# A change to a kernel

A Trainium2 kernel in Tile. Each change is traced through the code before it is run; then its result is given, and at the end why.

## The inputs

From the reference program:

~~~python
D_MODEL = 1024
BATCH = 1
SEQ = 1024
DEPTH = 1
DEC_BATCH = 8
DEC_SEQ = 1
PAST_LEN = 2048
PAGE_SIZE = 128
MIX_WIDTH = 2 * D_MODEL
SSD_WIDTH = MIX_WIDTH // 2
SSD_HEAD_DIM = 64
SSD_HEADS = SSD_WIDTH // SSD_HEAD_DIM
SSD_GROUPS = 4
SSD_HEADS_PER_GROUP = SSD_HEADS // SSD_GROUPS
SSD_STATE = 128
SSD_CHUNK = 128
CONV_W = 4
CONV_DIM = SSD_WIDTH + 2 * SSD_GROUPS * SSD_STATE
ATT_WIDTH = MIX_WIDTH // 4
ATT_HEAD_DIM = 64
ATT_HEADS = ATT_WIDTH // ATT_HEAD_DIM
DILATED_PAIRS = ((128, 1), (512, 4), (2048, 16))
MAX_WINDOW = 2048
ATT_BLOCK = 128
ROPE_THETA = 500000.0
ROPE_DIM = ATT_HEAD_DIM // 4
MEM_LEN = 256
CROSS_WIDTH = MIX_WIDTH // 4
CROSS_HEADS = 4
CROSS_HEAD_DIM = CROSS_WIDTH // CROSS_HEADS
NORM_EPS = 1e-6
N_IN = 2 * SSD_WIDTH + 2 * SSD_GROUPS * SSD_STATE + SSD_HEADS + 4 * ATT_WIDTH + 2 * CROSS_WIDTH
kernel_name = 'hymba_ssd_dilated_swa_memxattn_step'
F32 = jnp.float32
~~~

The reference program's inputs, by name, type and shape:

~~~text
x_prompt: float32 [1, 1024, 1024]
x_sample: float32 [8, 1, 1024]
mem_prompt: float32 [1, 256, 1024]
cache_win_k: float32 [1, 8, 2048, 8, 64]
cache_win_v: float32 [1, 8, 2048, 8, 64]
cache_mem_k: float32 [1, 8, 256, 4, 128]
cache_mem_v: float32 [1, 8, 256, 4, 128]
state_conv: float32 [1, 8, 3, 2048]
state_ssm: float32 [1, 8, 16, 64, 128]
pos_sample: int32 [8, 1]
ln_g: float32 [1, 1024]
w_in: float32 [1, 1024, 6160]
conv_w: float32 [1, 4, 2048]
conv_b: float32 [1, 2048]
dt_bias: float32 [1, 16]
a_log: float32 [1, 16]
d_skip: float32 [1, 16]
ssd_norm_g: float32 [1, 1024]
mem_norm_g: float32 [1, 1024]
w_mem_kv: float32 [1, 1024, 1024]
w_out: float32 [1, 2048, 1024]
final_norm_g: float32 [1024]
~~~

## The kernel

This version passes the check below. Parts that the changes do not touch are left out, as marked.

~~~python
import math
from collections import deque
from contextlib import ExitStack
import numpy as np
import concourse.bass as bass
import concourse.tile as tile
from concourse import mybir
from concourse._compat import with_exitstack
F32 = mybir.dt.float32
F32R = mybir.dt.float32r
I32 = mybir.dt.int32
AF = mybir.ActivationFunctionType
ALU = mybir.AluOpType
AX = mybir.AxisListType
PSUM = bass.MemoryType.PSUM
DRAM = bass.MemoryType.DRAM
P = 128
D = 1024
S = 1024
NB = 8
NT = S // P
KT = D // P
TOK = S + NB
CH = TOK // 3
EPS = 1e-6
BIG = 1.0e30
HUGE = 3.0e38
C_Z, C_X, C_B, C_C, C_DT = 0, 1024, 2048, 2560, 3072
C_Q, C_K, C_V, C_GA, C_QC, C_GC = 3088, 3600, 4112, 4624, 5136, 5648
@with_exitstack
def hybrid_step(ctx: ExitStack, tc: tile.TileContext, i, o):
    nc = tc.nc
    PE, ACT, DVE, POOL, SP = nc.tensor, nc.scalar, nc.vector, nc.gpsimd, nc.sync
    const = ctx.enter_context(tc.tile_pool(name="const", bufs=1))
    dram = ctx.enter_context(tc.tile_pool(name="dram", bufs=1, space=DRAM))
    phase = {}
    def psum_phase(name, **bufs):
        if phase:
            phase["guard"].__exit__(None, None, None)
        phase["guard"] = tc.tile_pool(name="psum" + name, bufs=1, space=PSUM, reuse_waits="tile")
        phase["pool"], phase["bufs"] = phase["guard"].__enter__(), bufs
    def bank(tag, name):
        return phase["pool"].tile([P, 512], F32, tag=tag, name=name, bufs=phase["bufs"][tag])
    psum_phase("A", acc=2, sc=2, tp=2, o=2)
    def load(name, shape, dt=F32, src=None, pool=const):
        t = pool.tile(shape, dt, tag=name, name=name)
        late(SP.dma_start(t, i[name] if src is None else src))
        return t
    hold = []
    def late(ins):
        if hold:
            after(hold[0], ins)
    def as32(ap):
        return ap.bitcast(F32)
    def split(h, l, src, hi=ACT, lo=POOL, mid=None):
        if hi is ACT:
            ACT.copy(h, src)
        else:
            hi.tensor_copy(h, src)
        lo.tensor_tensor(l, src, as32(h), op=ALU.subtract)
    ident = const.tile([P, P], F32, tag="ident", name="ident")
    identr = const.tile([P, P], F32R, tag="identr", name="identr")
    nhalf = const.tile([P, 1], F32, tag="nhalf", name="nhalf")
    POOL.memset(nhalf, -0.5)
    def rstd(out, ss, n, scale, eps):
        POOL.tensor_scalar(out, ss, scale, eps, op0=ALU.mult, op1=ALU.add)
        POOL.tensor_tensor(out, out, nhalf[:n], op=ALU.pow)
    guards = {}
    def open_pool(name, side="left"):
        guards[name] = tc.tile_pool(name=name, bufs=1, side=side, reuse_waits="tile")
        return guards[name].__enter__()
    def close_pool(*names):
        for name in names:
            guards.pop(name).__exit__(None, None, None)
# ... lines 75 to 77 left out
    def add(name, prepare, work, bar=False):
        fill.append([name, prepare, work, None, bar])
    def spend(ns):
        now[0] += ns
        for b in list(background):
            if now[0] >= b[0]:
                wait = next(b[1], None)
                if wait is None:
                    background.remove(b)
                else:
                    b[0] = now[0] + wait
    def ahead(most=2):
        for n, x in enumerate(list(fill)[:most]):
            if x[3] is None and not (n and fill[0][4] and fill[0][0] != "weights"):
                x[3] = (x[1](),)
    def step():
        while item or fill:
            if not item:
                ahead()
                x = fill.popleft()
                item.append((x[0], x[2](*x[3])))
            ns = next(item[0][1], None)
            if ns is not None:
                spend(ns)
                return ns
            finished.add(item.pop()[0])
        return 0
    def until(name):
        while name not in finished:
            if not step():
                assert name in finished, name
    def drain():
        while step():
            pass
    def drive(main, ratio):
        owed = 0.0
        for ns in main:
            owed += -ns if ns < 0 else ns * ratio
            if ns > 0:
                spend(ns)
            while owed > 0:
                ns = step()
                if not ns:
                    owed = 0.0
                owed -= ns
    def later(ns, work):
        background.append([now[0] + ns, work])
    def settle():
        while background:
            b = min(background)
            now[0] = max(now[0], b[0])
            spend(0)
    def product():
        return next(x for x in reversed(nc.cur_bb.bb.instructions) if x.engine == mybir.EngineType.PE)
    def after(product, ins):
        sync = mybir.DependencyInfo(mybir.DependencyClass.Sync, mybir.DependencyReason.DATA)
        tc.add_manual_dep(ins.ins, product.name, sync, reason="pace")
    small = ctx.enter_context(tc.tile_pool(name="small", bufs=1))
    sm_ = lambda shape, tag: small.tile(shape, F32, tag=tag, name=tag)
# ... lines 137 to 139 left out
    cat_d = dram.tile([2, NT, P, 8, P], F32, tag="cat_d", name="cat_d")
    z_d = dram.tile([8, P, S], F32, tag="z_d", name="z_d")
    w2_ = open_pool("w2", "right")
    hp_ = open_pool("hpool", "right")
    hTh = hp_.tile([P, KT, TOK], F32R, tag="hTh", name="hTh")
    hTl = hp_.tile([P, KT, TOK], F32R, tag="hTl", name="hTl")
# ... lines 146 to 149 left out
    def wpiece(name, src, n, start=None):
        if name in ("k3", "v2", "v3"):
            raw = xp_.tile([P, D], F32, tag="x", name="raw_" + name, bufs=2).rearrange("p (k n) -> p k n", k=2)
        elif name in ("q2", "q3"):
            raw = xp_.tile([P, 4, 512], F32, tag="mth" if name == "q2" else "mtl", name="raw_" + name)[:, :2]
        else:
            raw = wp_.tile([P, 2, 512], F32, tag="raw", name="raw_" + name, bufs=2)
# ... lines 157 to 160 left out
        h = wp_.tile([P, 2, 512], F32R, tag="wh", name="wh_" + name, bufs=5)
        l = wp_.tile([P, 2, 512], F32R, tag="wl", name="wl_" + name, bufs=5)
        split(h[:, :, :n], l[:, :, :n], raw[:, :, :n], lo=DVE)
        return h, l
    def wslot(name, cols, start=None, pieces=range(4)):
        out = []
        for j in pieces:
            off, src = 0, []
            for c0, n in cols:
                src.append((i["w_in"][256 * j:256 * j + 256, c0:c0 + n], off))
                off += n
            out.append(wpiece(f"{name}{j}", src, off, start))
        return out
    def tok_major(ps, slot, xh, xl, n=512, middle=None):
        for kt in range(KT):
            if kt == KT // 2 and middle:
                middle()
            wh, wl = (t[:, kt % 2, :n] for t in slot[kt // 2])
            PE.matmul(ps, lhsT=xh(kt), rhs=wh, start=(kt == 0), stop=False)
            PE.matmul(ps, lhsT=xh(kt), rhs=wl, start=False, stop=(kt == KT - 1 and not xl))
            if xl:
                PE.matmul(ps, lhsT=xl(kt), rhs=wh, start=False, stop=(kt == KT - 1))
            spend(640.0 if xl else 427.0)
    low = [DVE]
    def fslot(name, c0, n=P, w=None, start=None):
        raw = w2_.tile([P, KT, P], F32, tag="fraw", name="raw_" + name, bufs=2)[:, :, :n]
        load = SP.dma_start(raw, (i["w_in"] if w is None else w)[:, c0:c0 + n].rearrange("(k p) n -> p k n", p=P))
        if start:
            after(start, load)
        h = w2_.tile([P, KT, P], F32R, tag="fwh", name="wh_" + name, bufs=2)[:, :, :n]
        l = w2_.tile([P, KT, P], F32R, tag="fwl", name="wl_" + name, bufs=2)[:, :, :n]
        split(h, l, raw, lo=low[0])
        return h, l
    q_d = dram.tile([S, 512], F32, tag="q_d", name="q_d")
    def gain(name, pool):
        t = pool.tile([P, D], F32, tag="gain", name=name)
        SP.dma_start(t, i[name].unsqueeze(0).to_broadcast([P, D]))
        return t
    def norm_T(pool, name, src, n, g, dh, dl):
        x = pool.tile([P, D], F32, tag="x", name="x_" + name, bufs=2)[:n]
        SP.dma_start(x, src)
        sq = pool.tile([P, D], F32, tag="xsq", name="xsq_" + name)[:n]
        ss = pool.tile([P, 1], F32, tag="ss", name="ss_" + name, bufs=2)[:n]
        ACT.activation(sq, x, AF.Square, accum_out=ss)
        rs = pool.tile([P, 1], F32, tag="rs", name="rs_" + name, bufs=2)[:n]
# ... lines 206 to 216 left out
    def gain_of(name):
        def get():
            if name not in gains:
                gains[name] = gain(name, xp_)
            return gains[name]
        return get
    norms = {}
    def norm_start(T):
        if T in range(NT + 1):
            cs = slice(T * P, T * P + P) if T < NT else slice(S, TOK)
            src = i["x_prompt"][cs] if T < NT else i["x_sample"]
            high, low = (hTh[:, :, cs], hTl[:, :, cs]) if T < NT else (hTs[:, :, :NB], hTs[:, :, NB:])
            norms[T] = norm_T(xp_, f"{T}", src, cs.stop - cs.start, gain_of("ln_g"), high, low)
        elif T in ("m0", "m1"):
            ms = slice(int(T[1]) * P, int(T[1]) * P + P)
            norms[T] = norm_T(xp_, T, i["mem_prompt"][ms], P, gain_of("mem_norm_g"), mth[:, :, ms], mtl[:, :, ms])
        if T in norms:
            next(norms[T])
    def norm_end(T):
        for _ in norms.pop(T, ()):
            pass
    hTs = xc_.tile([P, KT, 2 * NB], F32R, tag="hTs", name="hTs")
# ... lines 239 to 241 left out
    slot = wslot("q", [(C_Q, 512)], pieces=range(2))
# ... lines 243 to 246 left out
    def rope(out, x, n, c, s, eng):
        t = xp_.tile([P, 4, 8, 8], F32, tag="ropet", name="ropet")[:n]
        cb, sb = (v.unsqueeze(1).to_broadcast([n, 8, 8]) for v in (c, s))
        x1, x2 = x[:, :, 0:8], x[:, :, 8:16]
        eng.tensor_tensor(t[:, 0], x1, cb, op=ALU.mult)
        eng.tensor_tensor(t[:, 1], x2, sb, op=ALU.mult)
        eng.tensor_tensor(t[:, 2], x2, cb, op=ALU.mult)
        eng.tensor_tensor(t[:, 3], x1, sb, op=ALU.mult)
        eng.tensor_tensor(out[:, :, 0:8], t[:, 0], t[:, 1], op=ALU.subtract)
        eng.tensor_tensor(out[:, :, 8:16], t[:, 2], t[:, 3], op=ALU.add)
    def feature_tile(name, c0, done, m=P):
        def work(wh, wl):
            for c in range(3):
                ps = bank("acc", f"{name}_{c}")[:m, :CH]
                cs = slice(c * CH, (c + 1) * CH)
                for kt in range(KT):
                    PE.matmul(ps, lhsT=wh[:, kt], rhs=hTh[:, kt, cs], start=(kt == 0), stop=False)
                    PE.matmul(ps, lhsT=wl[:, kt], rhs=hTh[:, kt, cs], start=False, stop=False)
                    PE.matmul(ps, lhsT=wh[:, kt], rhs=hTl[:, kt, cs], start=False, stop=(kt == KT - 1))
                    if kt == KT - 1:
                        done(ps, c, cs)
                    yield 437.0
        add(name, lambda: fslot(name, c0, m), lambda slot: work(*slot))
    def gate(acc, key, kt, gs, name):
        def done(ps, c, cs):
            t = gp_.tile([P, CH], F32, tag="gt", name=f"gt_{name}{c}", bufs=2)
            g = gp_.tile([P, CH], F32, tag="gg", name=f"gg_{name}{c}", bufs=3)
            ACT.activation(t, ps, AF.Tanh, scale=0.5)
            DVE.scalar_tensor_tensor(g, t, 1.0, ps, op0=ALU.add, op1=ALU.mult)
            n = min(cs.stop, S) - cs.start
            assert key in finished, key
            a = acc[kt % 4]
            v = a[:, cs.start:cs.start + n]
            POOL.tensor_tensor(v, v, g[:, :n], op=ALU.mult)
            if n < CH:
                POOL.tensor_scalar(gs, g[:, n:], 0.5, None, op0=ALU.mult)
                SP.dma_start(cat_d[0, :, :, kt].rearrange("t p n -> p t n"), a.rearrange("p (t n) -> p t n", n=P))
        return done
    def z_tile(f):
        zs_ = []
        def done(ps, c, cs):
            if c == 0:
                zs_.append(gp_.tile([P, S], F32, tag="z", name=f"z{f}"))
            z = zs_[0]
            t = gp_.tile([P, CH], F32, tag="gt", name=f"tz{f}{c}", bufs=2)
            ACT.activation(t, ps, AF.Tanh, scale=0.5)
            n = min(cs.stop, S) - cs.start
            DVE.scalar_tensor_tensor(z[:, cs.start:cs.start + n], t[:, :n], 1.0, ps[:, :n], op0=ALU.add, op1=ALU.mult)
            if n < CH:
                DVE.scalar_tensor_tensor(zs[:, f], t[:, n:], 1.0, ps[:, n:], op0=ALU.add, op1=ALU.mult)
                SP.dma_start(z_d[f], z)
        feature_tile(f"z{f}", C_Z + P * f, done)
    def sample_attention(b_, name, H, sets, q_rows, rows_k, rows_v, scale, new, out):
        hd, R = 512 // H, NB * H
        t_ = lambda shape, tag, bufs=1: b_.tile(shape, F32, tag=tag, name=tag + name, bufs=bufs)
        wide = lambda tag, bufs: b_.tile([P, 512], F32, tag=tag, name=tag + name, bufs=bufs)
# ... lines 303 to 313 left out
        W = sets * P + (NB if new else 0)
# ... lines 315 to 348 left out
        tp = bank("tp", f"sP{name}")
# ... lines 350 to 362 left out
        def load_v(n):
            if n < len(order):
                g, s_, c = order[n]
                tiles[n] = wide("kt", 5)
                SP.dma_start(tiles[n], rows_v(4 * g + c, s_))
# ... lines 368 to 389 left out
    CS = 128 ** -0.5
# ... lines 391 to 393 left out
    def sample_cross(b_):
        qc_d = dram.tile([NB, 512], F32, tag="qc_d", name="qc_d")
        tp = bank("tp", "qcT")
        for c in range(4):
            PE.transpose(tp[:NB, c * P:(c + 1) * P], qcs[:, c], ident)
        qcr = b_.tile([NB, 512], F32, tag="qcr", name="qcr")
        DVE.tensor_copy(qcr, tp[:NB])
        SP.dma_start(qc_d, qcr)
        mem = lambda a: lambda b, s_: a[b, s_ * P:(s_ + 1) * P]
        yield from sample_attention(b_, "m", 4, 2, qc_d, mem(ck), mem(cv), CS, None, oXs)
    def samples():
        yield from sample_attention(sa_, "w", 8, 3, qs_d, win(wk), win(wv), 0.125, (o["win_k_s"], o["win_v_s"], 3.0), oAs)
        while "qc3" not in finished:
            yield 1000.0
        yield from sample_cross(sa_)
    qs_d = dram.tile([NB, 512], F32, tag="qs_d", name="qs_d")
    mth = xp_.tile([P, KT, 256], F32R, tag="mth", name="mth")
    mtl = xp_.tile([P, KT, 256], F32R, tag="mtl", name="mtl")
    def join(out, ps, low):
        DVE.tensor_copy(out[:2 * NB], ps[:2 * NB])
        SP.dma_start(low, out[NB:2 * NB])
        DVE.tensor_tensor(out[:NB], out[:NB], low, op=ALU.add)
    def token_tile(name, T, out, row, middle=None):
# ... lines 417 to 419 left out
        t = xp_.tile([P, 512], F32, tag="qkv", name=f"{name}sb{T}", bufs=2)
# ... lines 421 to 423 left out
        else:
            tok_major(ps[:2 * NB], slot, lambda kt: hTs[:, kt], None)
            join(t, ps, xp_.tile([P, D], F32, tag="xsq", name=f"{name}low")[:NB, :512])
# ... lines 427 to 433 left out
    def memory_tile(f, slot):
        wh, wl = slot
        ps = bank("acc", f"mem{f}")[:, :256]
        for kt in range(KT):
            PE.matmul(ps, lhsT=wh[:, kt], rhs=mth[:, kt], start=(kt == 0), stop=False)
            PE.matmul(ps, lhsT=wl[:, kt], rhs=mth[:, kt], start=False, stop=False)
            PE.matmul(ps, lhsT=wh[:, kt], rhs=mtl[:, kt], start=False, stop=(kt == KT - 1))
        t = xp_.tile([P, 512], F32, tag="qkv", name=f"mkv{f}", bufs=2)[:, :256]
        DVE.tensor_copy(t, ps)
        SP.dma_start(o["mem_k" if f < 4 else "mem_v"][:, f % 4], t)
        spend(2600.0)
    def next_norm(T):
        def middle():
            norm_start(T + 2)
            norm_end(T + 1)
            if T + 1 == NT:
                for k, t in enumerate((hTh, hTl)):
                    POOL.tensor_copy(t[:, :, S:], hTs[:, :, k * NB:(k + 1) * NB])
        return middle
# ... lines 453 to 456 left out
    posf = xc_.tile([NB, 1], F32, tag="posf", name="posf")
    DVE.tensor_copy(posf, pos)
    ang = xc_.tile([NB, 8], F32, tag="ang", name="ang")
    DVE.tensor_scalar(ang, inv, posf, None, op0=ALU.mult)
    turn = xc_.tile([NB, 8], F32, tag="turn", name="turn")
    turni = xc_.tile([NB, 8], I32, tag="turni", name="turni")
# ... lines 463 to 465 left out
    red = xc_.tile([NB, 8], F32, tag="red", name="red")
# ... lines 467 to 471 left out
    for sign in (1.0, -1.0):
        over = xc_.tile([NB, 8], F32, tag=f"over{sign}", name="over")
# ... lines 474 to 476 left out
    sin_s = xc_.tile([NB, 8], F32, tag="sin_s", name="sin_s")
    cos_s = xc_.tile([NB, 8], F32, tag="cos_s", name="cos_s")
    halfpi = xc_.tile([NB, 1], F32, tag="halfpi", name="halfpi")
    POOL.memset(halfpi, math.pi / 2)
    ACT.activation(sin_s, red, AF.Sin)
    neg = xc_.tile([NB, 8], F32, tag="neg", name="neg")
# ... lines 483 to 496 left out
    selr = small.tile([32, 16], F32R, tag="selr", name="selr")
# ... lines 498 to 503 left out
    for T in range(1, NT + 1):
# ... lines 505 to 510 left out
    slot = wslot("k", [(C_K, 512)], start)
    for T in (0, NT, *range(1, NT)):
# ... lines 513 to 517 left out
        elif T in (2, 4):
            norm_end(f"m{T // 2 - 1}")
    slot = wslot("v", [(C_V, 512)])
    mem_w = [fslot("m0", 0, w=i["w_mem_kv"], start=start)]
    for T in (0, NT, *range(1, NT)):
# ... lines 523 to 532 left out
    mkh = cp_.tile([P, 4, 256], F32R, tag="mkh", name="mkh")
    mkl = cp_.tile([P, 4, 256], F32R, tag="mkl", name="mkl")
    mvh = cp_.tile([P, 2, 4, P], F32R, tag="mvh", name="mvh")
    mvl = cp_.tile([P, 2, 4, P], F32R, tag="mvl", name="mvl")
    q_c, cacc = {}, {}
    def q_tile(c):
        def done(ps, n, cs):
            if n == 0:
                q_c[c] = [cp_.tile([P, S], F32R, tag=t, name=f"{t}{c}", bufs=3) for t in ("qch", "qcl")]
            qh, ql = q_c[c]
            e = min(cs.stop, S) - cs.start
            split(qh[:, cs.start:cs.start + e], ql[:, cs.start:cs.start + e], ps[:, :e], lo=DVE)
            if e < CH:
                DVE.tensor_copy(qcs[:, c], ps[:, e:])
        feature_tile(f"qc{c}", C_QC + P * c, done)
    def cross_attention():
        units = [(c, b, t) for c in range(4) for b in range(2) for t in range(2)]
        ps, pts, N = {}, {}, len(units)
        for n in range(N + 3):
            if n < N:
# ... lines 553 to 556 left out
                mx = cp_.tile([P, 3, 2], F32, tag="cmx", name=f"cmx{n}", bufs=4)
                p = ps[n] = cp_.tile([P, 2, 256], F32, tag="cp", name=f"cp{n}", bufs=3)
                for k in range(2):
                    T = 4 * b + 2 * t + k
# ... lines 561 to 572 left out
            if 2 <= n < N + 2:
# ... lines 574 to 578 left out
                pts[n - 2] = [cp_.tile([P, 2, 256], F32R, tag=x, name=f"{x}{n}", bufs=2) for x in ("cpth", "cptl")]
                split(*pts[n - 2], tp, lo=DVE)
                yield 436.0
            if n >= 3:
# ... lines 583 to 591 left out
                if t == 1:
                    if b == 0:
                        cacc[c] = ca_.tile([P, S], F32, tag="cacc", name=f"cacc{c}", bufs=4)
# ... lines 595 to 599 left out
        q_tile(c)
    for f in range(8):
        t = cp_.tile([P, 256], F32, tag="mkr", name=f"mkr{f}", bufs=2)
        SP.dma_start(t, o["mem_k" if f < 4 else "mem_v"][:, f % 4])
        if f < 4:
            split(mkh[:, f], mkl[:, f], t)
        else:
            if f == 4:
                until("qc1")
            tp = bank("tp", f"mvT{f}")
            for m in range(2):
                PE.transpose(tp[:, m * P:(m + 1) * P], t[:, m * P:(m + 1) * P], ident)
            for _ in range(3):
                step()
            split(mvh[:, :, f - 4], mvl[:, :, f - 4], tp[:, :256].rearrange("p (m d) -> p m d", m=2), lo=DVE)
    gates = lambda c: feature_tile(f"gc{c}", C_GC + P * c, gate(cacc, f"cross{c}", 4 + c, gsX[:, c], f"x{c}"))
    q_tile(3)
    z_tile(0)
    for c in range(4):
        gates(c)
    z_tile(1)
    until("qc2")
    drive(cross_attention(), 1.1)
    until("gc3")
    settle()
    close_pool("cpool", "cacc", "saw")
    psum_phase("B2", acc=2, sc=2, tp=2, o=2)
    ap_ = open_pool("apool")
    mask1, mask3 = load("mask1", [P, 256], pool=ap_), load("mask3", [P, P], pool=ap_)
    selw = load("selw", [16, 8, P], pool=ap_)
    ml_d = dram.tile([4, 96, P], F32, tag="ml_d", name="ml_d")
    aacc = {}
    kl, halves = [], [slice(64 * h, 64 * h + 64) for h in range(2)]
    for h in range(2):
        kl.append(ap_.tile([P, S], F32R, tag=f"kl{h}", name=f"kl{h}"))
        POOL.memset(as32(kl[h][halves[1 - h]]), 0.0)
    raw_qk, qk = {}, {}
    def load_qk(hp, c):
        hs = slice(hp * P, (hp + 1) * P)
        raw_qk[hp, c] = [ap_.tile([P, 4, 2, 64], F32, tag=t, name=f"{t}_{hp}{c}") for t in ("qt", "kt")]
        for t, src in zip(raw_qk[hp, c], (q_d, o["win_k"])):
            SP.dma_start(t, src[512 * c:512 * c + 512, hs].rearrange("(c p) (h d) -> p c h d", p=P, h=2))
    def split_qk(hp, c):
        qt, kt = raw_qk.pop((hp, c))
        qs4 = ap_.tile([P, 4, 4, 64], F32R, tag="qs4", name=f"qs4_{hp}{c}")
        ks4 = ap_.tile([P, 4, 2, 2, 64], F32R, tag="ks4", name=f"ks4_{hp}{c}")
        kls = ap_.tile([P, 4, 2, 64], F32R, tag="kls", name=f"kls_{hp}{c}")
        ACT.copy(qs4[:, :, 0:4:3], qt)
        POOL.tensor_tensor(qs4[:, :, 1:3], qt, as32(qs4[:, :, 0:4:3]), op=ALU.subtract)
        ACT.copy(ks4.rearrange("p c h t d -> p (c h) t d"),
                 kt.rearrange("p c h d -> p (c h) d").unsqueeze(2).to_broadcast([P, 8, 2, 64]))
        POOL.tensor_tensor(kls, kt, as32(ks4[:, :, :, 0]), op=ALU.subtract)
        qk[hp, c] = qs4, ks4, kls
    def window_attention(hp):
        hs = slice(hp * P, (hp + 1) * P)
        big = lambda tag, dt=F32, bufs=1: ap_.tile([P, S], dt, tag=tag, name=f"{tag}_{hp}", bufs=bufs)
        q2, q4, kk = ([big(f"{t}{h}", F32R) for h in range(2)] for t in ("q2", "q4", "kk"))
        win_v = o["win_v"][:, hs]
        if (hp, 0) not in qk:
            load_qk(hp, 0)
            split_qk(hp, 0)
            yield -12000.0
        for c in range(2):
            rows = slice(512 * c, 512 * c + 512)
            if c == 1:
                yield -3500.0
            if c == 0:
                load_qk(hp, 1)
            qs4, ks4, kls = qk.pop((hp, c))
            qv, kv, lv = (t.rearrange(s) for t, s in ((qs4, "p c b d -> p c (b d)"), (ks4, "p c h t d -> p c h (t d)"), (kls, "p c h d -> p c (h d)")))
            for dst, src in ((q2[0], lambda b: qv[:, b, 0:P]), (kk[0], lambda b: kv[:, b, 0]), (q2[1], lambda b: qv[:, b, P:2 * P]),
                             (kk[1], lambda b: kv[:, b, 1]), (None, lambda b: lv[:, b])):
                tp = bank("tp", f"qkT_{hp}{c}")
                for b in range(4):
                    PE.transpose(tp[:, b * P:(b + 1) * P].bitcast(F32R), src(b), identr)
                if dst is None:
                    for h in range(2):
                        ACT.copy(kl[h][halves[h], rows], tp[halves[h]])
                else:
                    ACT.copy(dst[:, rows], tp)
                    if dst in q2:
                        DVE.tensor_copy(q4[q2.index(dst)].rearrange("p (r c m) -> p r c m", r=4, c=2)[:, :, c], tp.rearrange("p (m r) -> p r m", r=4))
                yield 336.0
            if c == 0:
                split_qk(hp, 1)
        v1, v2, v3 = (ap_.tile([P, 8, P], F32, tag=f"v{n}", name=f"v{n}_{hp}") for n in range(3))
        SP.dma_start(v1, win_v.rearrange("(b p) d -> p b d", p=P))
        for b in range(2):
            SP.dma_start(v2[:, 4 * b:4 * b + 4], win_v[512 * b:512 * b + 512].rearrange("(p r) d -> p r d", r=4))
        SP.dma_start(v3, win_v.rearrange("(p r) d -> p r d", r=8))
        ml = ap_.tile([P, 2, 2, 3, 8], F32, tag="ml", name=f"ml_{hp}")
        acc = ap_.tile([P, 8, 3, P], F32, tag="acc", name=f"acc_{hp}")
        by4 = lambda t: t.rearrange("p (r m) -> p r m", r=4)
        units = []
        for T in range(8):
            first = max(T - 1, 0)
            units.append((0, T, q2, lambda t, T=T: t[:, 128 * T:128 * T + 128], lambda t, T=T, f=first: t[:, 128 * f:128 * T + 128],
                          [(v1, t) for t in range(first, T + 1)]))
        for b in range(2):
            for r in range(4):
                units.append((1, r * 2 + b, q4, lambda t, r=r, b=b: by4(t)[:, r, 128 * b:128 * b + 128], lambda t, r=r, b=b: t[:, r:512 * b + 512:4],
                              [(v2, 4 * t + r) for t in range(b + 1)]))
        for r in range(8):
            units.append((2, r, q4, lambda t, r=r: by4(t)[:, r % 4, r // 4::2], lambda t, r=r: t[:, r::8], [(v3, r)]))
        ps, pts, ob, N = {}, {}, None, len(units)
        def scores(n):
            nonlocal ob
            if n < N:
                pair, u, q, qs_, ks_, vts = units[n]
                w = len(vts) * P
                mask = mask3 if pair == 2 else mask1[:, 256 - w:]
                sc = bank("sc", f"sc_{hp}{n}").rearrange("p (h k) -> p h k", h=2)
                for h in range(2):
                    PE.matmul(sc[:, h, :w], lhsT=qs_(q[h]), rhs=ks_(kk[h]), start=True, stop=False)
                    PE.matmul(sc[:, h, :w], lhsT=qs_(q[h]), rhs=ks_(kl[h]), start=False, stop=True)
                for h in range(2):
                    p = ps[n, h] = ap_.tile([P, 256], F32, tag="p", name=f"p_{hp}{n}{h}", bufs=8)
                    mx, den = ml[:, 0, h, pair, u:u + 1], ml[:, 1, h, pair, u:u + 1]
                    DVE.tensor_tensor_reduce(out=p[:, :w], in0=sc[:, h, :w], in1=mask, scale=-0.125, scalar=HUGE,
                                             op0=ALU.add, op1=ALU.min, accum_out=mx)
                    ACT.activation(p[:, :w], p[:, :w], AF.Exp, scale=-1.0, bias=mx, accum_out=den)
                return 4 * max(116.0, w / 2.4 + 12.0)
            return 0.0
        def transposed(n):
            nonlocal ob
            if 3 <= n < N + 3:
                k = len(units[n - 3][5])
                tp = bank("tp", f"pT_{hp}{n}").rearrange("p (h k) -> p h k", h=2)
                pt = pts[n - 3] = ap_.tile([P, 2, 256], F32, tag="pt", name=f"pt_{hp}{n}", bufs=3)
                for h in range(2):
                    p = ps.pop((n - 3, h))
                    for t in range(k):
                        PE.transpose(tp[:, h, t * P:(t + 1) * P], p[:, t * P:(t + 1) * P], ident)
                DVE.tensor_copy(pt[:, :, :k * P], tp[:, :, :k * P])
                return 218.0 * k
            return 0.0
        def values(n):
            nonlocal ob
            if n >= 5:
                m = n - 5
                pair, vts, pt = units[m][0], units[m][5], pts.pop(m)
                if m % 4 == 0:
                    ob = bank("o", f"o_{hp}{m}").rearrange("p (b q) -> p b q", b=4)
                for t, (v, b) in enumerate(vts):
                    for h in range(2):
                        PE.matmul(ob[halves[h], m % 4], lhsT=v[:, b, halves[h]], rhs=pt[:, h, t * P:(t + 1) * P],
                                  start=(t == 0), stop=(t == len(vts) - 1), skip_group_check=True)
                if m % 4 == 3:
                    g = m // 4 % 2
                    if pair == 0:
                        dst, src = acc[:, 4 * g:4 * g + 4, 0], ob
                    elif pair == 1:
                        dst = acc[:, 4 * g:4 * g + 4, 1].rearrange("p t (i r) -> p r t i", r=4)
                        src = ob.rearrange("p r (t i) -> p r t i", t=4)
                    else:
                        dst = acc[:, :, 2].rearrange("p t (i r) -> p r t i", r=8)[:, 4 * g:4 * g + 4]
                        src = ob.rearrange("p r (t i) -> p r t i", t=8)
                    ACT.copy(dst, src)
                return 218.0 * len(vts)
            return 0.0
        for n in range(N + 5):
            if hp < 3 and n == 14:
                load_qk(hp + 1, 0)
            if hp < 3 and n == 18:
                split_qk(hp + 1, 0)
            for work in ((scores, values), (transposed,)):
                ns = sum(w(n) for w in work)
                if ns:
                    yield ns
        later(0.0, merge(hp, ml, acc))
    def merge(hp, ml, acc):
        tp = bank("tp", f"mlT_{hp}")
        PE.transpose(tp[:96, :P], ml.rearrange("p a h r u -> p (a h r u)"), ident)
        mlT = ap_.tile([96, P], F32, tag="mlT", name=f"mlT_{hp}", bufs=1)
        DVE.tensor_copy(mlT, tp[:96, :P])
        SP.dma_start(ml_d[hp], mlT)
        rb = ap_.tile([16, 2, 3, P], F32, tag="rb", name=f"rb_{hp}", bufs=1)
        for a in range(2):
            src = ml_d[hp, a * 48:(a + 1) * 48].rearrange("(h r u) n -> r h (u n)", h=2, r=3)
            SP.dma_start(rb[:, a, 0], src[0].rearrange("h (t n) -> h t n", t=8))
            for h in range(2):
                SP.dma_start(rb[8 * h:8 * h + 8, a, 1], src[1, h].rearrange("(r t m) -> t r m", r=4, t=8))
                SP.dma_start(rb[8 * h:8 * h + 8, a, 2], src[2, h].rearrange("(r t m) -> t r m", r=8, t=8))
        nat = ap_.tile([16, 2, 3, P], F32, tag="nat", name=f"nat_{hp}", bufs=1)
        POOL.tensor_copy(nat[:, :, 0], rb[:, :, 0])
        for a in range(2):
            POOL.tensor_copy(nat[:, a, 1].rearrange("p (m r) -> p r m", r=4), rb[:, a, 1].rearrange("p (r m) -> p r m", r=4))
            POOL.tensor_copy(nat[:, a, 2].rearrange("p (m r) -> p r m", r=8), rb[:, a, 2].rearrange("p (r m) -> p r m", r=8))
        mm = ap_.tile([16, P], F32, tag="mm", name=f"mm_{hp}", bufs=1)
        wt = ap_.tile([16, 3, P], F32, tag="wt", name=f"wt_{hp}", bufs=1)
        DVE.tensor_tensor(mm, nat[:, 0, 0], nat[:, 0, 1], op=ALU.min)
        DVE.tensor_tensor(mm, mm, nat[:, 0, 2], op=ALU.min)
        bc = lambda t: t.unsqueeze(1).to_broadcast([16, 3, P])
        DVE.tensor_tensor(wt, bc(mm), nat[:, 0], op=ALU.subtract)
        ACT.activation(wt, wt, AF.Exp)
        DVE.tensor_tensor(nat[:, 1], wt, nat[:, 1], op=ALU.mult)
        DVE.tensor_tensor(mm, nat[:, 1, 0], nat[:, 1, 1], op=ALU.add)
        DVE.tensor_tensor(mm, mm, nat[:, 1, 2], op=ALU.add)
        DVE.reciprocal(mm, mm)
        DVE.scalar_tensor_tensor(wt, wt, 0.5, bc(mm), op0=ALU.mult, op1=ALU.mult)
        yield 13000.0
        flat_ = lambda t: t.rearrange("p k n -> p (k n)")
        for T in range(8):
            wb = bank("o", f"wb_{hp}{T}")[:, :3 * P]
            PE.matmul(wb, lhsT=selw[:, T], rhs=flat_(wt), start=True, stop=True)
            DVE.tensor_tensor(flat_(acc[:, T]), flat_(acc[:, T]), wb, op=ALU.mult)
            yield 650.0
        aacc[hp] = ap_.tile([P, S], F32, tag="att", name=f"att_{hp}")
        out_ = aacc[hp].rearrange("p (t n) -> p t n", n=P)
        for half in (slice(0, 4), slice(4, 8)):
            POOL.tensor_tensor(acc[:, half, 0], acc[:, half, 0], acc[:, half, 1], op=ALU.add)
            DVE.tensor_tensor(out_[:, half], acc[:, half, 0], acc[:, half, 2], op=ALU.add)
        finished.add(f"att{hp}")
    low[0] = POOL
    def projections(names):
        for name in names.split():
            n = int(name[-1])
            if name[0] == "z":
                z_tile(n)
            else:
                feature_tile(name, C_GA + P * n, gate(aacc, f"att{n}", n, gsA[:, n], f"a{n}"))
    for hp, names in enumerate(("z2 z3", "z4 ga0", "z5 ga1", "z6 ga2")):
        projections(names)
        drive(window_attention(hp), 0.8)
    drain()
    projections("z7 ga3")
    until("z7")
    settle()
    drain()
    DVE.tensor_tensor(catAXs[:, :4], oAs, gsA, op=ALU.mult)
    DVE.tensor_tensor(catAXs[:, 4:], oXs, gsX, op=ALU.mult)
    close_pool("apool", "gp")
    psum_phase("C", acc=2, sc=2, tp=3, o=1)
    zp_ = open_pool("zpool")
    cvA_ = open_pool("convA")
    cv_ = open_pool("conv")
    sc_ = open_pool("scpool")
    cvB_ = open_pool("convB")
    dp_ = open_pool("dpool", "right")
    one = lambda shape, tag, dt=F32: sc_.tile(shape, dt, tag=tag, name=tag)
    tmp = lambda shape, tag, dt=F32: dp_.tile(shape, dt, tag=tag, name=tag)
    dtT = zp_.tile([P, TOK], F32, tag="zt", name="dtT", bufs=3)[:32]
    dt, acs, dtd, cd = one([P, 9, 16], "dt"), *(one([P, 8, 16], n) for n in ("acs", "dtd", "cd"))
    nacs = one([P, 8, 16], "nacs")
    rows = one([32, S], "rows", F32R)
    flat = lambda t: t.rearrange("p t h -> p (t h)")
    def dt_slot():
        raw = w2_.tile([P, KT, P], F32, tag="fraw", name="raw_dt", bufs=2)[:, :, :16]
        SP.dma_start(raw, i["w_in"][:, C_DT:C_DT + 16].rearrange("(k p) n -> p k n", p=P))
        w = w2_.tile([P, KT, P], F32R, tag="fwh", name="w_dt", bufs=2)[:, :, :32]
        split(w[:, :, :16], w[:, :, 16:], raw, lo=DVE)
        return w
    def dt_raw(w):
        for c in range(3):
            ps = bank("acc", f"dt_{c}")[:32, :CH]
            cs = slice(c * CH, (c + 1) * CH)
            for kt in range(KT):
                PE.matmul(ps, lhsT=w[:, kt], rhs=hTh[:, kt, cs], start=(kt == 0), stop=False)
                PE.matmul(ps, lhsT=w[:, kt], rhs=hTl[:, kt, cs], start=False, stop=(kt == KT - 1))
                yield 290.0
            ACT.copy(dtT[:, cs], ps)
        later(4000.0, dt_work())
    def dt_work():
        u = tmp([P, 9, 16], "dtu")
        tp = bank("tp", "dtt")
        for T in range(9):
            n = P if T < 8 else NB
            PE.transpose(tp[:n, 32 * T:32 * T + 32], dtT[:, T * P:T * P + n], ident[:32, :32])
        DVE.memset(u[:, 8], 0.0)
        v = tp[:, :256].rearrange("p (t a h) -> p t a h", a=2, h=16)
        DVE.tensor_tensor(u[:, :8], v[:, :, 0], dtb.unsqueeze(1).to_broadcast([P, 8, 16]), op=ALU.add)
        DVE.tensor_tensor(u[:, :8], v[:, :, 1], u[:, :8], op=ALU.add)
        DVE.tensor_tensor(u[:NB, 8], tp[:NB, 256:272], dtb[:NB], op=ALU.add)
        DVE.tensor_tensor(u[:NB, 8], tp[:NB, 272:288], u[:NB, 8], op=ALU.add)
        e, s_, q_, pl = (tmp([P, 9, 16], f"dt{n}") for n in "esqp")
        DVE.tensor_scalar(e, u, -1.0, None, op0=ALU.mult)
        DVE.tensor_tensor(e, e, u, op=ALU.min)
        ACT.activation(e, e, AF.Exp)
        DVE.tensor_scalar(s_, e, 2.0, None, op0=ALU.add)
        DVE.reciprocal(s_, s_)
        DVE.tensor_tensor(s_, s_, e, op=ALU.mult)
        DVE.tensor_tensor(q_, s_, s_, op=ALU.mult)
        DVE.tensor_scalar(pl, q_, 1.0 / 17, None, op0=ALU.mult)
        for k in range(15, 1, -2):
            DVE.scalar_tensor_tensor(pl, pl, 1.0 / k, q_, op0=ALU.add, op1=ALU.mult)
        DVE.scalar_tensor_tensor(pl, pl, 1.0, s_, op0=ALU.add, op1=ALU.mult)
        DVE.tensor_scalar(u, u, 0.0, None, op0=ALU.max)
        DVE.scalar_tensor_tensor(dt, pl, 2.0, u, op0=ALU.mult, op1=ALU.add)
        DVE.tensor_copy(dts, dt[:NB, 8])
        adt = tmp([P, 8, 16], "adt")
        DVE.tensor_tensor(adt, dt[:, :8], nega.unsqueeze(1).to_broadcast([P, 8, 16]), op=ALU.mult)
        yield 11000.0
        cs_p, tot_p = bank("sc", "cs_p"), bank("sc", "tot_p")
        PE.matmul(cs_p[:, :P], lhsT=tri, rhs=flat(adt), start=True, stop=True)
        PE.matmul(tot_p[:, :P], lhsT=ones, rhs=flat(adt), start=True, stop=True)
        DVE.tensor_copy(flat(acs), cs_p[:, :P])
        POOL.tensor_scalar(nacs, acs, -1.0, None, op0=ALU.mult)
        DVE.tensor_tensor(flat(dtd), tot_p[:, :P], flat(acs), op=ALU.subtract)
        ACT.activation(cd, tot_p[:, :P].rearrange("p (t h) -> p t h", h=16), AF.Exp)
        ACT.activation(dtd, dtd, AF.Exp)
        DVE.tensor_tensor(dtd, dtd, dt[:, :8], op=ALU.mult)
        ac2 = tmp([P, 8, 2, 16], "ac2", F32R)
        split(ac2[:, :, 0], ac2[:, :, 1], acs)
        yield 1500.0
        for b in range(2):
            tp = bank("tp", f"rows{b}")
            for T in range(4):
                PE.transpose(tp[:32, T * P:(T + 1) * P].bitcast(F32R), ac2[:, 4 * b + T].rearrange("p a h -> p (a h)"), identr)
            DVE.tensor_copy(rows[:, 512 * b:512 * b + 512], tp[:32])
    cvp = one([P, 16, 3], "cvp")
    ss_d = dram.tile([4, S], F32, tag="ss_d", name="ss_d")
    rs_d = dram.tile([4, S], F32, tag="rs_d", name="rs_d")
    def conv_tile(ft, pool, key):
        state = []
        def done(ps, c, cs):
            if c == 0:
                state.append(cv_.tile([P, 3 + TOK], F32, tag="xb", name=f"xb{ft}", bufs=2))
                POOL.memset(state[0][:, 0:3], 0.0)
            xb = state[0]
            ACT.copy(xb[:, 3 + cs.start:3 + cs.stop], ps)
            if c < 2:
                return
            POOL.tensor_copy(cvp[:, ft], xb[:, S:S + 3])
            POOL.tensor_copy(xsr[:, ft], xb[:, 3 + S:])
            xc = xconv[key] = pool.tile([P, S], F32, tag=key[0], name=f"xc{ft}")
            ACT.activation(xc, xb[:, 3:3 + S], AF.Identity, scale=cw[:, ft, 3:4], bias=cb[:, ft:ft + 1])
            for k in range(3):
                DVE.scalar_tensor_tensor(xc, xb[:, k:k + S], cw[:, ft, k:k + 1], xc, op0=ALU.mult, op1=ALU.add)
            for b in range(2):
                half = slice(512 * b, 512 * b + 512)
                t = cv_.tile([P, 512], F32, tag="tanh", name=f"th{ft}{b}")
                ACT.activation(t, xc[:, half], AF.Tanh)
                DVE.scalar_tensor_tensor(xc[:, half], t, 1.0, xc[:, half], op0=ALU.add, op1=ALU.mult)
        feature_tile(f"conv{ft}", C_X + P * ft, done)
    xconv = {}
    def conv_group(g):
        pool = (cvA_, cvB_)[g % 2]
        for key, ft in (("xB", 8 + g), ("x0", 2 * g), ("xC", 12 + g), ("x1", 2 * g + 1)):
            conv_tile(ft, pool, (key, g))
    def ssd_group(g):
        Bt, Ct = xconv["xB", g], xconv["xC", g]
        xt = [xconv["x0", g], xconv["x1", g]]
        zt = {}
        for f in (2 * g, 2 * g + 1):
            zt[f] = zp_.tile([P, TOK], F32, tag="zt", name=f"zt{f}", bufs=3)[:, :S]
            SP.dma_start(zt[f], z_d[f])
        hs = slice(4 * g, 4 * g + 4)
        bc64 = lambda t, n=4: t.unsqueeze(2).to_broadcast([P, n, 64])
        cols = lambda T: slice(T * P, (T + 1) * P)
        halves = [slice(512 * b, 512 * b + 512) for b in range(2)]
        xds, xes, bts, sts, cbms, ms, cxs, st = {}, {}, {}, {}, {}, {}, {}, None
        sts[0] = None
        for k in range(14):
            if k < 8:
                T, c = k, cols(k)
                tp = bank("tp", f"xT{g}{T}")
                for n, t in enumerate((xt[0], xt[1], Bt)):
                    PE.transpose(tp[:, cols(n)], t[:, c], ident)
                x4 = tp[:, :256].rearrange("p (h d) -> p h d", h=4)
                xds[T] = sp_.tile([P, 4, 64], F32, tag="xdt", name=f"xdt{g}{T}", bufs=8)
                DVE.tensor_tensor(xds[T], x4, bc64(dt[:, T, hs]), op=ALU.mult)
                xes[T] = sp_.tile([P, 4, 64], F32, tag="xdd", name=f"xdd{g}{T}", bufs=3)
                DVE.tensor_tensor(xes[T], x4, bc64(dtd[:, T, hs]), op=ALU.mult)
                bts[T] = sp_.tile([P, P], F32, tag="bt", name=f"bt{g}{T}", bufs=3)
                DVE.tensor_copy(bts[T], tp[:, 256:384])
                yield 327.0
            if k in (1, 5):
                b = k // 4
                cbp = bank("sc", f"cb{g}{b}")
                for T in range(4):
                    c = cols(4 * b + T)
                    PE.matmul(cbp[:, cols(T)], lhsT=Bt[:, c], rhs=Ct[:, c], start=True, stop=True)
                cbms[b] = sp_.tile([P, 4, P], F32, tag="cbm", name=f"cbm{g}{b}", bufs=2)
                DVE.tensor_tensor(cbms[b], cbp.rearrange("p (t l) -> p t l", t=4), tri.unsqueeze(1).to_broadcast([P, 4, P]), op=ALU.mult)
                yield 872.0
            if k >= 6:
                u = k - 6
                b, h = u // 4, u % 4
                jp, j = h // 2, h % 2
                if j == 0:
                    yb = bank("o", f"y{g}{u}")
                m, cx, o_ = ms.pop(u), cxs.pop(u), slice(64 * j, 64 * j + 64)
                for n in range(4):
                    T = 4 * b + n
                    off = sts[T] is not None
                    PE.matmul(yb[o_, cols(n)], lhsT=xds[T][:, h], rhs=m[:, n], start=True, stop=not off, skip_group_check=True)
                    if off:
                        PE.matmul(yb[o_, cols(n)], lhsT=sts[T][:, h], rhs=cx[:, cols(n)], start=False, stop=True, skip_group_check=True)
                if j == 1:
                    f = 2 * g + jp
                    yt = sp_.tile([P, 512], F32, tag="yt", name=f"yt{g}{u}")
                    DVE.scalar_tensor_tensor(yt, xt[jp][:, halves[b]], dsk[:, f:f + 1], yb, op0=ALU.mult, op1=ALU.add)
                    POOL.tensor_tensor(zt[f][:, halves[b]], zt[f][:, halves[b]], yt, op=ALU.mult)
                yield 1000.0
            if 2 <= k < 10:
                u = k - 2
                b, h = u // 4, u % 4
                ab = bank("sc", f"ab{g}{u}")
                PE.matmul(ab, lhsT=selr[:, 4 * g + h:4 * g + h + 1].to_broadcast([32, P]), rhs=rows[:, halves[b]], start=True, stop=True)
                m = ms[u] = sp_.tile([P, 4, P], F32, tag="m", name=f"m{g}{u}", bufs=4)
                here = acs[:, 4 * b:4 * b + 4, 4 * g + h:4 * g + h + 1]
                DVE.tensor_tensor(m, ab.rearrange("p (t l) -> p t l", t=4), here.to_broadcast([P, 4, P]), op=ALU.min)
                for T in range(4):
                    ACT.activation(m[:, T], m[:, T], AF.Exp, bias=nacs[:, 4 * b + T, 4 * g + h:4 * g + h + 1])
                DVE.tensor_tensor(m, m, cbms[b], op=ALU.mult)
                cx = cxs[u] = sp_.tile([P, 512], F32, tag="cx", name=f"cx{g}{u}", bufs=3)
                ACT.activation(cx, ab, AF.Exp)
                POOL.tensor_tensor(cx, cx, Ct[:, halves[b]], op=ALU.mult)
                yield 213.0
            if 2 <= k < 10:
                T = k - 2
                sn = bank("tp", f"sn{g}{T}")[:, :256]
                PE.matmul(sn, lhsT=bts.pop(T), rhs=xes.pop(T).rearrange("p h d -> p (h d)"), start=True, stop=True)
                new = sp_.tile([P, 4, 64], F32, tag="st", name=f"st{g}{T}", bufs=8)
                sn4 = sn.rearrange("p (h d) -> p h d", h=4)
                if st is None:
                    DVE.tensor_copy(new, sn4)
                else:
                    stc = sp_.tile([P, 4, 64], F32, tag="stc", name=f"stc{g}{T}")
                    POOL.tensor_tensor(stc, st, bc64(cd[:, T, hs]), op=ALU.mult)
                    DVE.tensor_tensor(new, stc, sn4, op=ALU.add)
                st = sts[T + 1] = new
                yield 432.0
        tp = bank("tp", f"fin{g}")
        for k in range(2):
            PE.transpose(tp[:, cols(k)], st[:, 2 * k:2 * k + 2].rearrange("p h d -> p (h d)"), ident)
        so = sp_.tile([P, 256], F32, tag="so", name=f"so{g}", bufs=1)
# ... lines 1027 to 1029 left out
    def group_norm(g, zt):
        sqs = {}
        for b in range(2):
            for f in range(2):
                sqs[b, f] = zp_.tile([P, 512], F32, tag="sq", name=f"sq{g}{b}{f}", bufs=4)
# ... lines 1035 to 1043 left out
        sr = zp_.tile([P, 256], F32, tag="sr", name=f"sr{g}", bufs=1)
# ... lines 1045 to 1047 left out
        rs = zp_.tile([P, 8], F32, tag="rs", name=f"rs{g}", bufs=1)
# ... lines 1049 to 1052 left out
        for b in range(2):
            half = slice(512 * b, 512 * b + 512)
            rb = zp_.tile([P, 512], F32, tag="rsb", name=f"rsb{g}{b}", bufs=1)
# ... lines 1056 to 1069 left out
    def out_piece(stage, half, q):
        r0 = 1024 * (1 - stage) + 256 * q
        name = f"oraw{stage}{half}{q}"
        if stage and (4 * half + q) % 3 == 2:
            raw = b_.tile([P, D], F32, tag="oraw", name=name)
        else:
            raw = cv_.tile([P, 3 + TOK], F32, tag="xb", name=name, bufs=2)
        raw = raw[:, :1024].rearrange("p (k n) -> p k n", k=2)
        SP.dma_start(raw, i["w_out"][r0:r0 + 256, 512 * half:512 * half + 512].rearrange("(k p) n -> p k n", p=P))
        wh = out["ow"].tile([P, 2, 512], F32R, tag="owh", name=f"owh{stage}{half}{q}", bufs=8)
        wl = out["ow"].tile([P, 2, 512], F32R, tag="owl", name=f"owl{stage}{half}{q}", bufs=8)
        split(wh, wl, raw, lo=DVE if stage or q % 2 else POOL)
        pieces[half, q] = wh, wl
    def out_chunk(stage, *Ts, fin=None):
        rows = lambda T: P if T < NT else NB
        def prepare():
            x = []
            for T in Ts:
                n = rows(T)
                if T < NT:
                    xh, xl = (w2_.tile([P, 8, P], F32R, tag=t, name=f"o{t}{stage}{T}", bufs=2) for t in ("fwh", "fwl"))
                else:
                    both = out["ow"].tile([P, 8, 2 * NB], F32R, tag="oxs", name=f"oxs{stage}")
                    xh, xl = both[:, :, :NB], both[:, :, NB:]
                if T < NT:
                    ct = w2_.tile([P, 8, P], F32, tag="fraw", name=f"oct{stage}{T}", bufs=2)
# ... lines 1096 to 1100 left out
                if stage == 1:
                    xt = fin.tile([P, D], F32, tag="ox", name=f"ox{T}", bufs=2)[:n]
# ... lines 1103 to 1106 left out
        def norm(T, sq):
            n, y = rows(T), yo[T][:rows(T)]
            if T == NT:
                sq = fin.tile([P, D], F32, tag="ox", name="olow", bufs=2)[:n]
                SP.dma_start(sq, yo[T][NB:2 * NB])
                DVE.tensor_tensor(y, y, sq, op=ALU.add)
            ss = fin.tile([P, 2], F32, tag="oss", name=f"oss{T}", bufs=2)[:n]
# ... lines 1114 to 1122 left out
        def work(xs):
            for half in range(2):
# ... lines 1125 to 1128 left out
                for at, (kt, n) in enumerate(steps):
                    T = Ts[n]
# ... lines 1131 to 1150 left out
    def open_out(_):
        close_pool("hpool")
        out["ow"] = open_pool("ow", "right")
        yo.extend(cvA_.tile([P, D], F32, tag=t, name=f"yo{T}") for T, t in enumerate(("xB", "x0", "xC", "x1")))
        out_chunk(0, 0, 1)
        for T in range(2, N1):
# ... lines 1157 to 1165 left out
    for g in range(3):
# ... lines 1167 to 1169 left out
        until(f"conv{9 + g}")
        drive(ssd_group(g), (2.0, 2.0, 2.9)[g])
    xs_d = dram.tile([NB, 1024], F32, tag="xs_d", name="xs_d")
    bc_d = dram.tile([2, NB, 512], F32, tag="bc_d", name="bc_d")
    dt_d = dram.tile([NB, 16], F32, tag="dt_d", name="dt_d")
    def sample_conv():
        all_ = zp_.tile([P, TOK], F32, tag="zt", name="sconv", bufs=3)
# ... lines 1177 to 1193 left out
        for q in range(4):
# ... lines 1195 to 1197 left out
            row = cv_.tile([P, 512], F32, tag="tanh", name=f"xrow{q}")[:NB]
# ... lines 1199 to 1203 left out
    later(12000.0, sample_conv())
    drive(ssd_group(3), 1.5)
    close_pool("spool", "convB", "scpool")
    def sample_ssm(b_):
        t_ = lambda shape, tag, bufs=1: b_.tile(shape, F32, tag=tag, name=tag, bufs=bufs)
# ... lines 1209 to 1221 left out
        y_d = dram.tile([NB, 1024], F32, tag="y_d", name="y_d")
# ... lines 1223 to 1247 left out
        tp = bank("tp", "ysT")
# ... lines 1249 to 1267 left out
    yo += [op2.tile([P, D], F32, tag=f"yo{T}", name=f"yo{T}") for T in range(N1, NT + 1)]
# ... lines 1269 to 1272 left out
    def next_weights(_):
        for half in range(2):
            for q in range(4):
                out_piece(1, half, q)
        yield from ()
# ... lines 1278 to 1285 left out
IN_SHAPES = ["x_prompt", "x_sample", "mem_prompt", "cache_win_k", "cache_win_v", "cache_mem_k", "cache_mem_v",
             "state_conv", "state_ssm", "pos_sample", "ln_g", "w_in", "conv_w", "conv_b", "dt_bias", "a_log",
             "d_skip", "ssd_norm_g", "mem_norm_g", "w_mem_kv", "w_out", "final_norm_g"]
OUTS = {
# ... lines 1290 to 1293 left out
def feature_tiles(a):
    a = a.reshape(a.shape[:-1] + (a.shape[-1] // P, P))
    return np.ascontiguousarray(np.moveaxis(a, (-1, -2), (0, 1)))
def arrays_in(inp):
# ... lines 1298 to 1325 left out
    out["sel"] = np.tile(np.eye(16, dtype=np.float32), (2, 1))
    return {n: np.ascontiguousarray(v) for n, v in out.items()}
def kernel(**inputs):
# ... lines 1329 to 1332 left out
    i = {n: nc.dram_tensor(n, a.shape, mybir.dt.from_np(a.dtype), kind="ExternalInput").ap() for n, a in arrays.items()}
    o = {n: nc.dram_tensor("o_" + n, s, F32, kind="ExternalOutput").ap() for n, s in OUTS.items()}
# ... lines 1335 to 1350 left out
~~~

## The check

Each version is built for the chip and then run in the instruction-level simulator with its race detector on. The run must end, and the outputs must be finite and agree with the reference within bounds. A version can fail by a data race, a semaphore race, a deadlock, NaN or inf, wrong values, a read of memory that it has not written, or a refusal by the build. The simulator fills memory that was never written with NaN and refuses most reads of bytes that still belong to an earlier tile. Tile gives a tile its slot at its first write; tiles of one tag take their slots in the order in which the code first writes them, while other ready work may be reordered; a deadlock over slots is found when the kernel is built. The race detector takes semaphore waits and drains, with what follows from them, as order. Queue order serves between TensorE's matmuls and transposes, except in the row-tile case below; on another engine it does not order a compute instruction's write after an earlier compute instruction's read, whatever the distance. It also counts as data races, when nothing orders them, two engines on one PSUM bank and 32-partition quadrant, reads included; two matmuls from different row tiles of one tiling mode into one bank and quadrant; and two Pool instructions in which different Q7 cores both read or both write the same 16 partitions, the cores being counted from each operand's start partition. A wait on an engine's compute instruction covers its earlier compute instructions. Most reads of SBUF or PSUM bytes last written under another tensor's name are refused, padding included.

## Change 1, to the kernel above

~~~diff
--- before.py
+++ after.py
@@ -797,7 +797,7 @@
         DVE.tensor_tensor(mm, mm, nat[:, 1, 2], op=ALU.add)
         DVE.reciprocal(mm, mm)
         DVE.scalar_tensor_tensor(wt, wt, 0.5, bc(mm), op0=ALU.mult, op1=ALU.mult)
-        yield 13000.0
+        yield 16000.0
         flat_ = lambda t: t.rearrange("p k n -> p (k n)")
         for T in range(8):
             wb = bank("o", f"wb_{hp}{T}")[:, :3 * P]
@@ -820,7 +820,7 @@
                 feature_tile(name, C_GA + P * n, gate(aacc, f"att{n}", n, gsA[:, n], f"a{n}"))
     for hp, names in enumerate(("z2 z3", "z4 ga0", "z5 ga1", "z6 ga2")):
         projections(names)
-        drive(window_attention(hp), 0.8)
+        drive(window_attention(hp), 0.65)
     drain()
     projections("z7 ga3")
     until("z7")
~~~

### Trace

1. The diff, in order.
   - `merge`: `yield 13000.0` becomes `yield 16000.0`. This is the pause before eight `wb` matmuls (PSUM tag "o", 2 slots) and the last reads of `acc` (SBUF tag "acc", one slot) and writes of "att" (one slot).
   - `drive(window_attention(hp), 0.8)` becomes 0.65: fewer projection steps per ns of attention. No operand, shape or index changes; only the order in which code is emitted moves.

2. Does the fill still empty, so that `assert key in finished, key` holds? One window_attention yields 3360 + 11253 + 7630 + 7630 = 29873 ns. At 0.65 plus the 3500 credit that gives 22918 ns. "z4 ga0" needs 48 steps of 437 = 20976 ns. The fill empties within each hp. In hp 0 the credit is 34918 ns, against at most about 31000 ns for z1 to z3.

3. When is `gate` for ga0 first called with att0? At step 32, which needs 0.65m + 3500 > 13547, so m is about 15460 and now about 29000 after hp 1 begins. merge(0) would end near 25000. The assertion holds. For hp 3, `until("z7")` and then `settle()` finish merge(3) before ga3's eighth step.

4. ml, one slot: ml_1 is first written in `scores(0)`. merge(0) transposes ml_0 at the first `spend(336)` of hp 1, earlier in code. Closed.

5. acc, one slot: acc_1 is first written by `ACT.copy(dst, src)` at n = 8 (m = 3). Is merge(0) fully emitted by then? Time is counted from the start of hp 1. merge(0) pauses at now = 336, so its target is 16336. Each yield spends its ns; then steps of 437 run while owed > 0.
   - After n = 4: M = 6376.7, credit 7644.8, 18 steps, now 14242.7.
   - n = 5: 692.7 and 436, one step after each: now 16245.3, still below 16336.
   - n = 6: 910.7 gives 17156, T = 0 is emitted, target 17806. A step gives 17593; 436 gives 18029, T = 1, target 18679; a step gives 18466.
   - n = 7: 910.7 gives 19376.7, T = 2; a step gives 19813.7; 436 gives 20249.7, T = 3, target 20899.7; a step gives 20686.7.
   - n = 8: the copy into acc_1 is emitted here, with T = 4 to 7 of merge(0) still to come.

6. Do the old numbers differ? With 13336 and 0.8, T = 0 comes at 13769, T = 1 at 14680, T = 2 at 15809, T = 3 at 16682, T = 4 at 18030, T = 5 at 18904, T = 6 at 19777, T = 7 at 20688. The final adds come at 21561, in the spend just before n = 8. The old constants emitted all of merge(0) before acc_1's first write.

7. Is a late merge fatal, or only a wait? The acc_1 copy waits for acc_0's slot, whose release needs every accessor, including the `DVE.tensor_tensor(flat_(acc[:, T]), ...)` of T = 4 to 7. Those need banks of tag "o". Continuing:
   - n = 8: 900 gives 21586.7, T = 4, target 22236.7; a step gives 22023.7; 436 gives 22459.7, T = 5, target 23109.7; a step gives 22896.7.
   - n = 9: m = 4, so `ob = bank("o", ...)` is a new tile, first written here. T = 6 and T = 7 follow it in code.

8. The two "o" slots at that point. One holds o_1 of m = 0, which is read by the blocked copy into acc_1. wb_4 and wb_5 pass in turn through the other. The tile of m = 4 takes that one next, and is released only after its own copy into acc_1 at n = 12. wb_6 comes after it in tag order and needs one of the two. So wb_6 waits for a copy into acc_1; that copy waits for acc_0's release; the release waits for the multiply that reads wb_6. The cycle is closed.

9. Can reordering break it? First writes of one tag keep code order, so wb_6 cannot pass the m = 4 tile and acc_1 cannot take its slot before acc_0's release. The left-out lines do not write tag "o" or "acc" of these pools in the printed path; background sample work does not alter `now`.

10. Weighing: the assertion, ml and att close; the acc and "o" cycle is certain at hp 1 and needs no particular schedule. Forecast: the build finds a slot deadlock.

Verdict before the run: it deadlocks (chance of passing: 4 in 100).

### Result

The version deadlocked.

~~~text
DeadlockException: Deadlock detected!
Tile v0_2_5481 (needed by I-5484, InstDMACopy from kernel.py::686) is waiting for a slot of tag 'v0' of pool 'apool' (bufs=1); all of that tag's slots are held by v0_1_4637.
Tile v1_2_5482 (needed by I-5485, InstDMACopy from kernel.py::688) is waiting for a slot of tag 'v1' of pool 'apool' (bufs=1); all of that tag's slots are held by v1_1_4638.
Tile v2_2_5483 (needed by I-5487, InstDMACopy from kernel.py::689) is waiting for a slot of tag 'v2' of pool 'apool' (bufs=1); all of that tag's slots are held by v2_1_4639.
Tile qt_30_5855 (needed by I-5857, InstDMACopy from kernel.py::641) is waiting for a slot of tag 'qt' of pool 'apool' (bufs=1); all of that tag's slots are held by qt_21_5311.
Tile kt_30_5856 (needed by I-5858, InstDMACopy from kernel.py::641) is waiting for a slot of tag 'kt' of pool 'apool' (bufs=1); all of that tag's slots are held by kt_21_5312.
Tile qs4_21_5403 (needed by I-5406, InstTensorCopy from kernel.py::647) is waiting for a slot of tag 'qs4' of pool 'apool' (bufs=1); all of that tag's slots are held by qs4_20_5124.
Tile ks4_21_5404 (needed by I-5408, InstTensorCopy from kernel.py::649) is waiting for a slot of tag 'ks4' of pool 'apool' (bufs=1); all of that tag's slots are held by ks4_20_5125.
Tile acc_1_4645 (needed by I-4844, InstTensorCopy from kernel.py::757) is waiting for a slot of tag 'acc' of pool 'apool' (bufs=1); all of that tag's slots are held by acc_0_3851.
Tile wh_ga1_5363 (needed by I-5365, InstTensorCopy from kernel.py::57) is waiting for a slot of tag 'fwh' of pool 'w2' (bufs=2); all of that tag's slots are held by wh_ga0_4519, wh_z5_5357.
Tile raw_ga2_6205 (needed by I-6206, InstDMACopy from kernel.py::187) is waiting for a slot of tag 'fraw' of pool 'w2' (bufs=2); all of that tag's slots are held by raw_ga1_5361, raw_z6_6199.
[cut]
~~~

## Why change 1 failed

Another version passed the same check. Against the failing version:

~~~diff
--- before.py
+++ after.py
@@ -800,7 +800,7 @@
         yield 16000.0
         flat_ = lambda t: t.rearrange("p k n -> p (k n)")
         for T in range(8):
-            wb = bank("o", f"wb_{hp}{T}")[:, :3 * P]
+            wb = bank("tp", f"wb_{hp}{T}")[:, :3 * P]
             PE.matmul(wb, lhsT=selw[:, T], rhs=flat_(wt), start=True, stop=True)
             DVE.tensor_tensor(flat_(acc[:, T]), flat_(acc[:, T]), wb, op=ALU.mult)
             yield 650.0
~~~

In `merge`, the pause and the drive ratio decide how late the eight `wb` multiplies are emitted. With 16000.0 and 0.65, only T = 0 to 3 of merge(0) come before n = 8 of the next head pair. There `ACT.copy(dst, src)` first writes acc_1, whose single slot acc_0 still holds. acc_0 cannot be released before the multiplies of T = 4 to 7, each of which needs a `bank("o", ...)`.

Tag "o" has two slots. One holds the m = 0 tile that the blocked copy reads. wb 4 and 5 pass through the other; then at n = 9 `ob = bank("o", f"o_{hp}{m}")` for m = 4 takes it, and its own copy goes into acc_1 too. wb 6 comes next in tag order and waits. The copy waits for acc_0, acc_0 for wb 6, wb 6 for the copy.

The message prints the first link, "Tile acc_1_4645 ... held by acc_0_3851"; the "o" link is likely in the part that is cut. The rule, that tiles of one tag get their slots in code order, comes from the stated check.

The passing kernel emitted all of merge(0) before n = 8. The repair moves `wb` to "tp", whose tiles are freed by copies that do not write `acc`. This removes the cycle and is a cure.

On a chip. The build stops while the instructions are being ordered, so no program exists and nothing reaches a chip.

The trace in hindsight. The forecast was right. Step 8 decided it, on the counts of steps 5 to 7, which recount exactly; step 6's old schedule does too, ending at 21561. Step 3's "merge(0) would end near 25000" is false: T = 6 comes at 23796.7, T = 7 at 24669.7 and the final adds at 26006.7, still below 29000, so the assertion holds. Step 2's "at most about 31000" is right: 71 steps of 437 make 31027, still under 34918. Step 9's "The left-out lines do not write tag "o"" holds for the PSUM pool of this phase: `settle()` finishes the background sample work before `psum_phase("B2")`. The result settles that acc_1 waits for acc_0; the "o" half rests on the code.

To carry over. When a change moves the emission time of background work that shares a two-slot PSUM tag with the main stream, count which of its tiles now fall after the main stream's first write to a single-slot buffer that the background work must release.
